# A change to a kernel

A Trainium2 kernel in Tile for eight cores. Each change is traced through the code before it is run; then its result is given, and at the end why.

## The inputs

From the reference program:

~~~python
D_MODEL = 1024
BATCH = 1
SEQ = 1024
DEPTH = 1
DEC_BATCH = 1
DEC_SEQ = 256
PAST_LEN = 128
GRID_W = 64
N_HEADS = 8
HEAD_DIM = 64
ATTN_WIDTH = N_HEADS * HEAD_DIM
CONV_WIDTH = D_MODEL - ATTN_WIDTH
WIN_H_MAX = 8
WIN_W = 16
Q_COL_BLOCK = 16
K_COL_BLOCK = Q_COL_BLOCK + WIN_W
D_FF = 2816
PROJ_WIDTH = 3 * ATTN_WIDTH + 3 * CONV_WIDTH + 2 * D_MODEL
DEEPNORM_ALPHA = (2 * DEPTH) ** 0.25
DEEPNORM_BETA = (8 * DEPTH) ** -0.25
LN_EPS = 1e-5
kernel_name = 'hybrid_natten_shortconv_deepnorm_encoder'
_first_inputs = setup_float32
_narrow_inputs = setup_float32
~~~

The reference program's inputs, by name, type and shape, before any split over the cores:

~~~text
x_prompt: bfloat16 [1, 1024, 1024]
x_sample: bfloat16 [1, 256, 1024]
w_in: bfloat16 [1, 1024, 5120]
b_in: bfloat16 [1, 5120]
attn_rpb: bfloat16 [1, 8, 15, 31]
sc_conv_w: bfloat16 [1, 3, 512]
sc_conv_b: bfloat16 [1, 512]
w_br_attn: bfloat16 [1, 512, 1024]
w_br_conv: bfloat16 [1, 512, 1024]
w_o: bfloat16 [1, 1024, 1024]
b_o: bfloat16 [1, 1024]
ln1_g: bfloat16 [1, 1024]
ln1_b: bfloat16 [1, 1024]
ffn_w_up: bfloat16 [1, 1024, 5632]
ffn_b_up: bfloat16 [1, 5632]
ffn_conv_w: bfloat16 [1, 3, 5632]
ffn_conv_b: bfloat16 [1, 5632]
ffn_w_down: bfloat16 [1, 2816, 1024]
ffn_b_down: bfloat16 [1, 1024]
ln2_g: bfloat16 [1, 1024]
ln2_b: bfloat16 [1, 1024]
~~~

## The kernel

This version passes the check below.

~~~python
import numpy as np
import concourse.bass as bass
from concourse import mybir
from concourse.masks import make_identity
BF = mybir.dt.bfloat16
F32 = mybir.dt.float32
OP = mybir.AluOpType
ACT = mybir.ActivationFunctionType
ALPHA = 2.0 ** 0.25
EPS = 1e-5
AXES = ("core_a", "core_b", "hbm")
NEG = -1e30
EARLY = 5
def input_shard_spec():
    return {
        "x_prompt": (None, AXES, None),
        "x_sample": (None, AXES, None),
        "attn_rpb": (None, AXES, None, None),
        "sc_conv_w": (None, None, AXES),
        "sc_conv_b": (None, AXES),
    }
def kernel(tc, ins, outs):
    nc = tc.nc
    pid = nc.partition_id()
    D = 1024
    KD = 8
    FF = 2816
    HT = 164
    xp = ins["x_prompt"][0]
    xs = ins["x_sample"][0]
    w_in = ins["w_in"][0]
    b_in = ins["b_in"][0]
    w_up = ins["ffn_w_up"][0]
    w_dn = ins["ffn_w_down"][0]
    qj = np.arange(64)
    js = np.clip(qj - 8, 0, 48)
    valid = (qj[None, :] >= js[:, None]) & (qj[None, :] < js[:, None] + 16)
    mask_np = np.where(valid, 0.0, NEG).astype(np.float32)
    mask_c = nc.inline_tensor(np.concatenate([mask_np, mask_np], 0), "attn_mask")
    pp = np.arange(128)
    tok_c = nc.inline_tensor(np.concatenate(
        [np.where(pp[:, None] % t == pp[None, :] % t, t / 128.0, 0.0) for t in (64, 32)], 1).astype(np.float32),
        "token_mean")
    edge_np = np.ones((8, 4), np.float32)
    edge_np[0, 0] = edge_np[0, 2] = 0.0
    edge_np[7, 1] = edge_np[7, 3] = 0.0
    edge_c = nc.inline_tensor(edge_np, "edge_mask")
    rpb_pad = nc.dram_tensor("rpb_pad", [64, 640], BF)
    from contextlib import ExitStack
    with ExitStack() as es:
        es.enter_context(tc.manual_schedule())
        P1 = es.enter_context(tc.sbuf_pool(name="p1", bufs=1))
        PE = es.enter_context(tc.sbuf_pool(name="pe", bufs=1))
        PW = es.enter_context(tc.sbuf_pool(name="pw", bufs=11))
        PR = es.enter_context(tc.sbuf_pool(name="pr", bufs=2))
        PH = es.enter_context(tc.sbuf_pool(name="ph", bufs=3))
        PS = es.enter_context(tc.psum_pool(name="ps", bufs=5))
        PT = es.enter_context(tc.psum_pool(name="pt", bufs=3))
        cursor = {"early": 0, "mid": 0, "late": 0}
        def shared(when, shape, dt, name):
            size = int(np.prod(shape[1:])) * (4 if dt == F32 else 2)
            off = cursor[when]
            cursor[when] = off + (size + 127) // 128 * 128
            return PE.tile(shape, dt, name=name, offset=off)
        def mm_bank():
            return PS.tile([128, 512], F32, name="mmb")
        def tr_bank(shape, dt):
            return PT.tile(shape, dt, name="trb")
        ident = P1.tile([128, 128], BF, name="ident")
        make_identity(nc, ident[:])
        ones = P1.tile([128, 128], BF, name="ones")
        nc.vector.memset(ones[:], 1.0 / D)
        half = P1.tile([128, 1], F32, name="half")
        nc.vector.memset(half[:], -0.5)
        ones_f = P1.tile([128, 1], F32, name="ones_f")
        nc.vector.memset(ones_f[:], 1.0)
        q = nc.gpsimd
        def wslot(shape):
            return PW.tile(shape, BF, name="wslot")
        xpn = shared("early", [128, D], BF, "xpn")
        xsn = shared("early", [32, D], BF, "xsn")
        nc.sync.dma_start(out=xpn[:], in_=xp)
        nc.sync.dma_start(out=xsn[:], in_=xs)
        rp = shared("early", [1, 640], BF, "rp")
        nc.vector.memset(rp[:], 0.0)
        rows = [shared("early", [128, 128], BF, f"rows{i}") for i in range(4)]
        for r in rows[::-1]:
            nc.vector.memset(r[:], 0.0)
        rA = shared("early", [128, 10, KD, 64], BF, "rA")
        rB = shared("early", [128, 10, KD, 64], BF, "rB")
        rS = shared("early", [128, 10, KD, 32], BF, "rS")
        nc.vector.memset(rA[:, 9], 0.0)
        nc.vector.memset(rB[:, 0], 0.0)
        nc.vector.memset(rS[:, 0:10:9], 0.0)
        wq = shared("early", [128, KD, 3, 2, 64], BF, "wq")
        w_in_k = w_in.rearrange("(k p) c -> p k c", p=128)
        for i in range(3):
            for h in range(2):
                nc.sync.dma_start(out=wq[:, :, i, h, :],
                                  in_=w_in_k[:, :, bass.ds(pid * 64 + (3 * h + i) * 512, 64)])
        Ts = shared("early", [128, 16, 64], BF, "Ts")
        Tn = shared("early", [128, 8, 64], BF, "Tn")
        q.dma_start(out=rp[:, 64:529], in_=ins["attn_rpb"][0, 0].rearrange("d c -> (d c)").unsqueeze(0))
        dummy = P1.tile([128, 4], F32, name="dummy")
        nc.scalar.activation(dummy[:, 0:1], half[:], ACT.Exp)
        junk = P1.tile([128, 512], BF, name="junk")
        nc.vector.memset(junk[:], 0.0)
        def warm(n):
            pb = mm_bank()
            for _ in range(n):
                nc.tensor.matmul(pb[:], lhsT=junk[:, 0:128], rhs=junk[:], start=True, stop=True)
        sxA = P1.tile([128, KD, 64], BF, name="sxA")
        sxB = P1.tile([128, KD, 64], BF, name="sxB")
        sxS = P1.tile([128, KD, 32], BF, name="sxS")
        xo = P1.tile([128, KD, HT], BF, name="xo")
        maskt = shared("early", [128, 64], F32, "maskt")
        pieces = [(rA[:, 1:9], sxA), (rB[:, 1:9], sxB), (rS[:, 1:9], sxS)]
        with tc.collective(replica_groups=[list(range(8))], shared_outs=[p_[0] for p_ in pieces], sems=3) as cc:
            for h in range(2):
                q.dma_start(out=rows[3][0:6, 64 * h:64 * h + 64],
                            in_=b_in[0:3072].rearrange("(g c) -> g c", g=6)[:, bass.ds(pid * 64, 64)])
            q.dma_start(out=rows[3][6:9, 64:128], in_=ins["sc_conv_w"][0])
            q.dma_start(out=rows[3][9:10, 64:128], in_=ins["sc_conv_b"][:, :])
            warm(3)
            tb = tr_bank([128, KD, 128], BF)
            for k in range(KD):
                nc.tensor.transpose(tb[:, k, :], xpn[:, k * 128:(k + 1) * 128], ident[:])
            nc.vector.tensor_copy(sxA[:], tb[:, :, 0:64])
            nc.vector.tensor_copy(sxB[:], tb[:, :, 64:128])
            tbs = tr_bank([128, KD, 32], BF)
            for k in range(KD):
                nc.tensor.transpose(tbs[:, k, :], xsn[:, k * 128:(k + 1) * 128], ident[0:32, 0:32])
            nc.vector.tensor_copy(sxS[:], tbs[:])
            incs = [cc.remote_dma_broadcast_einops(d, s_[:], remote_sem=sem, repeat="R p k t -> S p R k t")
                    for (d, s_), sem in zip(pieces, cc.sems)]
            for (d, s_), sem, inc in zip(pieces, cc.sems, incs):
                cc.wait_inc(sem, inc, acquire=[d])
        q.dma_start(out=rpb_pad[:, :], in_=rp[:].unsqueeze(1).to_broadcast([1, 64, 640]))
        nc.vector.tensor_copy(xo[:, :, 1:65], sxA[:])
        nc.vector.tensor_copy(xo[:, :, 65:129], sxB[:])
        nc.vector.tensor_copy(xo[:, :, 131:163], sxS[:])
        cw = ins["ffn_conv_w"][0]
        def rowload(tile, r0, n, src):
            q.dma_start(out=tile[r0:r0 + n, :], in_=src.rearrange("(n c) -> n c", c=128))
        rowload(rows[0], 88, 16, b_in[3072:5120])
        rowload(rows[0], 104, 8, ins["b_o"][0])
        rowload(rows[0], 112, 8, ins["ln1_g"][0])
        rowload(rows[0], 120, 8, ins["ln1_b"][0])
        rowload(rows[0], 0, 44, ins["ffn_b_up"][0])
        rowload(rows[0], 44, 44, cw[0])
        skew = bass.AP(rpb_pad, 79, [[639, 64], [31, 15], [1, 64]])
        q.dma_start(out=Ts[0:64, 0:15, :], in_=skew)
        q.dma_start(out=Ts[64:128, 1:16, :], in_=skew)
        q.dma_start(out=maskt[:], in_=mask_c[:, :])
        rowload(rows[1], 0, 44, cw[1])
        rowload(rows[1], 44, 44, cw[2])
        rowload(rows[2], 0, 44, ins["ffn_conv_b"][0])
        rowload(rows[2], 44, 8, ins["ffn_b_down"][0])
        def after_arrival(dma):
            tc.add_manual_dep(dma.ins, arrived.ins.name, mybir.DependencyInfo(
                mybir.DependencyClass.Sync, mybir.DependencyReason.DATA), reason="the all-gather goes first")
        pv = nc.vector.partition_id()
        arrived = nc.vector.tensor_copy(
            xo[:, :, 129:130], rA[:, bass.ds(pv + 2, 1), :, 0:1].rearrange("p r k t -> p (r k) t"))
        edge = P1.tile([128, 4], F32, name="edge")
        smalls = [(edge[:], edge_c[bass.ds(pid, 1), :].to_broadcast([128, 4]))]
        tok = P1.tile([128, 256], F32, name="tok")
        smalls.append((tok[:], tok_c[:, :]))
        g2 = [P1.tile([128, n], BF, name=f"g2{n}") for n in (512, 256)]
        b2 = [P1.tile([128, n], BF, name=f"b2{n}") for n in (512, 256)]
        for ts, src in ((g2, ins["ln2_g"][:, :]), (b2, ins["ln2_b"][:, :])):
            for t, n in zip(ts, (512, 256)):
                tk = n // 8
                for j in range(D // n):
                    smalls.append((t[tk * j:tk * j + tk, :], src[:, n * j:n * j + n].to_broadcast([tk, n])))
        def small():
            if smalls:
                o_, i_ = smalls.pop(0)
                nc.sync.dma_start(out=o_, in_=i_)
        wg = []
        for s in range(4):
            w = wslot([128, KD, 512])
            dma = nc.sync.dma_start(out=w[:], in_=w_in_k[:, :, 3072 + s * 512:3072 + (s + 1) * 512])
            if s == 0:
                after_arrival(dma)
            wg.append(w)
        wbr = []
        wba = ins["w_br_attn"][0].rearrange("(r p) c -> p r c", p=64)
        wbc = ins["w_br_conv"][0].rearrange("(r p) c -> p r c", p=64)
        for s in range(2):
            w = wslot([128, 8, 512])
            nc.sync.dma_start(out=w[0:64], in_=wba[:, :, s * 512:(s + 1) * 512])
            nc.sync.dma_start(out=w[64:128], in_=wbc[:, :, s * 512:(s + 1) * 512])
            small()
            wbr.append(w)
        wo = []
        w_o_k = ins["w_o"][0].rearrange("(k p) c -> p k c", p=128)
        for s in range(2):
            w = wslot([128, KD, 512])
            nc.sync.dma_start(out=w[:], in_=w_o_k[:, :, s * 512:(s + 1) * 512])
            small()
            wo.append(w)
        wu = []
        w_up_k = w_up.rearrange("(k p) c -> p k c", p=128)
        wd = []
        w_dn_k = w_dn.rearrange("(k p) c -> p k c", p=128)
        def load_up(ss, after=None):
            for s in ss:
                w = wslot([128, KD, 512])
                for h in range(2):
                    dma = nc.sync.dma_start(out=w[:, :, 256 * h:256 * h + 256],
                                            in_=w_up_k[:, :, FF * h + s * 256:FF * h + (s + 1) * 256])
                    if after is not None:
                        tc.add_manual_dep(dma.ins, after.ins.name, mybir.DependencyInfo(
                            mybir.DependencyClass.Sync, mybir.DependencyReason.DATA), reason="the all-to-all goes first")
                        after = None
                small()
                wu.append(w)
        def load_down():
            for s in range(6):
                n = 4 if s < 5 else 2
                w = wslot([128, 4, D])
                nc.sync.dma_start(out=w[:, 0:n, :], in_=w_dn_k[:, 4 * s:4 * s + n, :])
                wd.append(w)
        load_up(range(EARLY))
        warm(18)
        cols = P1.tile([128, 512], F32, name="cols")
        def columns(i):
            tb = tr_bank([128, 128], BF)
            nc.tensor.transpose(tb[:], rows[i][:], ident[:])
            nc.vector.tensor_copy(cols[:, i * 128:(i + 1) * 128], tb[:])
        columns(3)
        c_bup, c_w0, c_bg, c_bo, c_g1, c_b1 = 0, 44, 88, 104, 112, 120
        c_w1, c_w2, c_qkv, c_sc = 128, 172, 384, 390
        c_cb, c_bd = 256, 300
        def col(c):
            return cols[:, c:c + 1]
        qb = P1.tile([128, 4], F32, name="qb")
        nc.vector.memset(qb[0:64, 3:4], 0.125)
        nc.vector.memset(qb[64:128, 3:4], 1.0)
        nc.vector.tensor_scalar(qb[0:64, 0:1], cols[0:64, c_qkv:c_qkv + 1], 0.125, None, OP.mult)
        nc.vector.tensor_copy(qb[0:64, 1:3], cols[0:64, c_qkv + 1:c_qkv + 3])
        nc.vector.tensor_copy(qb[64:128, 0:3], cols[64:128, c_qkv + 3:c_qkv + 6])
        NT = 1280
        qkv = [shared("early", [128, NT], BF, f"qkv{i}") for i in range(3)]
        z = shared("early", [128, 1284], BF, "z")
        za = shared("mid", [128, 1284], BF, "za")
        for c0 in (0, 1025, 1026, 1283):
            nc.gpsimd.memset(z[64:128, c0:c0 + 1], 0.0)
        def part(ap, c):
            if c == 2:
                return ap[:, 1024:1280].rearrange("p (r t) -> p r t", t=32)
            return ap[:, 0:1024].rearrange("p (r h t) -> p r h t", h=2, t=64)[:, :, c, :]
        for c in range(3):
            src = (rA, rB, rS)[c]
            n = 512 if c < 2 else 256
            for i in range(3):
                pb = mm_bank()
                for k in range(KD):
                    nc.tensor.matmul(pb[:, 0:n], lhsT=wq[:, k, i].rearrange("p h c -> p (h c)"),
                                     rhs=src[:, 1:9, k, :], start=k == 0, stop=k == KD - 1)
                dst = part(qkv[i], c)
                sp = pb[:, 0:n].rearrange("p (r t) -> p r t", r=8)
                if i == 0:
                    nc.scalar.activation(dst, sp, ACT.Identity, bias=qb[:, 0:1], scale=qb[:, 3:4])
                elif i == 1:
                    nc.vector.tensor_scalar(dst, sp, qb[:, 1:2], None, OP.add)
                else:
                    nc.scalar.activation(dst, sp, ACT.Identity, bias=qb[:, 2:3])
            if c == 0:
                for h, n0 in ((0, 0), (1, 1)):
                    hp = slice(64 * h, 64 * h + 64)
                    mk = maskt[hp].unsqueeze(1)
                    nc.vector.tensor_tensor(Ts[hp, n0:n0 + 15], Ts[hp, n0:n0 + 15], mk.to_broadcast([64, 15, 64]), OP.add)
                    nc.vector.memset(Ts[hp, 15 * (1 - h)], 0.0)
                    nc.vector.tensor_copy(Tn[hp], Ts[hp, 3 + n0:11 + n0])
            if c == 1:
                nc.vector.tensor_copy(xo[:, :, 0:1], rB[:, bass.ds(pv, 1), :, 63:64].rearrange("p r k t -> p (r k) t"))
            if c == 2:
                nc.vector.tensor_copy(xo[:, :, 130:131], rS[:, bass.ds(pv, 1), :, 31:32].rearrange("p r k t -> p (r k) t"))
                nc.vector.tensor_copy(xo[:, :, 163:164], rS[:, bass.ds(pv + 2, 1), :, 0:1].rearrange("p r k t -> p (r k) t"))
            if c == 1:
                nc.vector.tensor_tensor(z[64:128, 1:1025], qkv[0][64:128, 0:1024], qkv[2][64:128, 0:1024], OP.mult)
        nc.vector.tensor_tensor(z[64:128, 1027:1283], qkv[0][64:128, 1024:1280], qkv[2][64:128, 1024:1280], OP.mult)
        qT, kT, vT = (t[0:64] for t in qkv)
        gbT = qkv[1][64:128]
        send = P1.tile([128, 8, HT], BF, name="send")
        recv = P1.tile([128, 8, HT], BF, name="recv")
        a2a = ExitStack()
        cc = a2a.enter_context(tc.collective(replica_groups=[list(range(8))], shared_outs=[recv[:]], sems=1))
        nc.gpsimd.memset(send[:, 0, 0:1], 0.0)
        nc.gpsimd.memset(send[:, 7, 129:130], 0.0)
        nc.gpsimd.memset(send[:, 0, 130:131], 0.0)
        nc.gpsimd.memset(send[:, 7, 163:164], 0.0)
        cs = lambda i: cols[64:128, c_sc + i:c_sc + i + 1]
        zb, ze = z[64:128], za[64:128, 1:1283]
        gp_ = nc.gpsimd
        gp_.tensor_scalar(ze, zb[:, 1:1283], cs(1), cs(3), OP.mult, OP.add)
        zt = shared("early", [128, 1284], BF, "zt")[64:128, 1:1283]
        for tap in (0, 2):
            gp_.tensor_scalar(zt, zb[:, tap:tap + 1282], cs(tap), None, OP.mult)
            gp_.tensor_tensor(ze, ze, zt, OP.add)
        gp_.tensor_tensor(send[64:128, :, 1:129], za[64:128, 1:1025].rearrange("p (s t) -> p s t", t=128),
                          gbT[:, 0:1024].rearrange("p (s t) -> p s t", t=128), OP.mult)
        gp_.tensor_tensor(send[64:128, :, 131:163], za[64:128, 1027:1283].rearrange("p (s t) -> p s t", t=32),
                          gbT[:, 1024:1280].rearrange("p (s t) -> p s t", t=32), OP.mult)
        def halos(eng, p0):
            s = send[p0:p0 + 64]
            eng.tensor_copy(s[:, 0:7, 129:130], s[:, 1:8, 1:2])
            eng.tensor_copy(s[:, 1:8, 0:1], s[:, 0:7, 128:129])
            eng.tensor_copy(s[:, 0:7, 163:164], s[:, 1:8, 131:132])
            eng.tensor_copy(s[:, 1:8, 130:131], s[:, 0:7, 162:163])
        halos(gp_, 64)
        st = P1.tile([128, 40], F32, name="st")
        gh = P1.tile([128, 16], F32, name="gh")
        tg = P1.tile([128, 16, HT], F32, name="tg")
        gates = iter(range(16))
        def gate():
            m = next(gates, None)
            if m is None:
                return
            pb = mm_bank()
            w = wg[m // 4]
            for k in range(KD):
                nc.tensor.matmul(pb[:, 0:HT], lhsT=w[:, k, (m % 4) * 128:(m % 4) * 128 + 128],
                                 rhs=xo[:, k, :], start=k == 0, stop=k == KD - 1)
            nc.scalar.activation(tg[:, m, :], pb[:, 0:HT], ACT.Tanh, bias=gh[:, m:m + 1], scale=0.5)
        Vn = shared("early", [128, 17, 64], BF, "Vn")
        groups = [(0, [128 * j for j in range(8)]), (8, [128 * j + 64 for j in range(7)]),
                  (15, [1024, 1152])]
        def v_group(base, offs):
            tb = tr_bank([128, 8, 64], BF)
            for j, o in enumerate(offs):
                nc.tensor.transpose(tb[:, j, :], vT[:, o:o + 128], ident[0:64, 0:64])
            nc.vector.tensor_copy(Vn[:, base:base + len(offs), :], tb[:, 0:len(offs), :])
        blocks = [(r, r + 1, True) for r in range(0, 16, 2)] + [(r, r + 1, False) for r in range(0, 4, 2)]
        state = {}
        def scores(n):
            i0, i1, prompt = blocks[n]
            nk = 512 if prompt else 256
            win = [min(max(i - 4, 0), 8) if prompt else 0 for i in (i0, i1)]
            tb0 = 0 if prompt else 1024
            bases = [w - i + 7 for w, i in zip(win, (i0, i1))]
            if bases[0] == bases[1]:
                assert bases[0] == 3
                table = Tn[:, 0:nk // 64, :]
            else:
                table = Ts[:, bases[0]:bases[0] + nk // 64, :]
            sb = mm_bank()
            for h, i in enumerate((i0, i1)):
                k0 = tb0 + 64 * win[h]
                nc.tensor.matmul(sb[64 * h:64 * h + 64, 0:nk], lhsT=qT[:, tb0 + 64 * i:tb0 + 64 * i + 64],
                                 rhs=kT[:, k0:k0 + nk], start=True, stop=True)
            s1 = PR.tile([128, 512], F32, name="s1")
            nm = st[:, 4 * n:4 * n + 1]
            nc.vector.tensor_tensor_reduce(s1[:, 0:nk], sb[:, 0:nk], table.rearrange("p a b -> p (a b)"),
                                           -1.0, 3e38, OP.add, OP.min, nm)
            pr = PR.tile([128, 512], BF, name="pr")
            sm = st[:, 4 * n + 1:4 * n + 2]
            nc.scalar.activation(pr[:, 0:nk], s1[:, 0:nk], ACT.Exp, bias=nm, scale=-1.0, accum_out=sm)
            state[n] = (win, nk, pr, sm)
        def normed(n):
            win, nk, pr, sm = state[n]
            rs = st[:, 4 * n + 2:4 * n + 3]
            nc.vector.reciprocal(rs, sm)
            pn = PR.tile([128, 512], BF, name="pn")
            nc.vector.tensor_scalar(pn[:, 0:nk], pr[:, 0:nk], rs, None, OP.mult)
            state[n] = (win, nk, pn)
        def turned(n):
            win, nk, pn = state[n]
            tb = tr_bank([128, 4, 128], BF)
            nch = nk // 128
            for c in range(nch):
                nc.tensor.transpose(tb[:, c, :], pn[:, c * 128:(c + 1) * 128], ident[:])
            pT = PR.tile([128, 4, 128], BF, name="pT")
            nc.vector.tensor_copy(pT[:, 0:nch, :], tb[:, 0:nch, :])
            state[n] = (win, nch, pT)
        def values(n):
            win, nch, pT = state.pop(n)
            i0, i1, prompt = blocks[n]
            yb = tr_bank([64, 128], F32)
            for h in range(2):
                for c in range(nch):
                    if not prompt:
                        vi = 15 + c
                    elif win[h] % 2 == 0:
                        vi = win[h] // 2 + c
                    else:
                        vi = 8 + (win[h] - 1) // 2 + c
                    nc.tensor.matmul(yb[:, 64 * h:64 * h + 64], lhsT=Vn[:, vi, :],
                                     rhs=pT[:, c, 64 * h:64 * h + 64], start=c == 0, stop=c == nch - 1)
            if prompt:
                nc.scalar.copy(send[0:64, i0 // 2, 1:129], yb[:])
            else:
                s0 = 4 * (i0 // 2)
                nc.scalar.copy(send[0:64, s0:s0 + 4, 131:163], yb[:].rearrange("p (s t) -> p s t", t=32))
        nb = len(blocks)
        for i in range(nb + 3):
            if i < nb:
                scores(i)
            if 1 <= i <= nb:
                normed(i - 1)
            if i < 3:
                v_group(*groups[i])
            if 1 <= i < 4:
                columns(i - 1)
            if i == 1:
                nc.vector.tensor_scalar(gh[:], cols[:, c_bg:c_bg + 16], 0.5, None, OP.mult)
            if i >= 1:
                gate()
            if 2 <= i < nb + 2:
                turned(i - 2)
            if i >= 3:
                values(i - 3)
        halos(nc.vector, 0)
        (rsem,) = cc.sems
        inc = cc.remote_dma_broadcast_einops(recv[:], send[:], remote_sem=rsem, rearrange="R p S t -> S p R t")
        cc.wait_inc(rsem, inc, acquire=[recv[:]])
        a2a.close()
        for _ in range(16):
            gate()
        xa = shared("late", [128, KD, HT], F32, "xa")
        for k in range(KD):
            nc.gpsimd.tensor_scalar(xa[:, k, :], xo[:, k, :], ALPHA, col(c_bo + k), OP.mult, OP.add)
        bup = cols[:, c_bup:c_bup + 44]
        w0 = cols[:, c_w0:c_w0 + 44]
        w2 = cols[:, c_w2:c_w2 + 44]
        vmin = shared("late", [128, HT], F32, "vmin")
        b1m = shared("late", [128, HT], BF, "b1m")
        cbias = shared("late", [128, 3, 44], F32, "cbias")
        ed = shared("late", [128, 44, 4], F32, "ed")
        ag = P1.tile([128, 16], F32, name="ag")
        em = P1.tile([128, 4], F32, name="em")
        def conv_constants():
            gp_.tensor_tensor(cbias[:, 0, :], bup, w0, OP.mult)
            gp_.tensor_tensor(cbias[:, 1, :], bup, w2, OP.mult)
            gp_.tensor_tensor(cbias[:, 2, :], bup, cols[:, c_w1:c_w1 + 44], OP.mult)
            gp_.tensor_tensor(cbias[:, 2, :], cbias[:, 2, :], cols[:, c_cb:c_cb + 44], OP.add)
            for i in range(2):
                gp_.tensor_tensor(cbias[:, 2, :], cbias[:, 2, :], cbias[:, i, :], OP.add)
            gp_.tensor_scalar(em[:], edge[:], -1.0, 1.0, OP.mult, OP.add)
            gp_.memset(vmin[:], EPS)
            gp_.memset(b1m[:], 1.0)
            for c0, st_, e0 in ((0, 163, 0), (129, 1, 1)):
                e1 = slice(e0, 4 if e0 == 0 else 3, 3 if e0 == 0 else 1)
                cc_ = slice(c0, c0 + st_ + 1, st_)
                gp_.tensor_scalar(vmin[:, cc_], em[:, e1], 1e36, EPS, OP.mult, OP.add)
                gp_.tensor_copy(b1m[:, cc_], edge[:, e1])
            gp_.tensor_scalar(b1m[:], b1m[:], col(c_b1), None, OP.mult)
            for i, side in ((0, 0), (1, 1), (2, 0), (3, 1)):
                gp_.tensor_scalar(ed[:, :, i], cbias[:, side, :], em[:, i:i + 1], None, OP.mult)
            gp_.tensor_scalar(ag[:, 0:8], cols[:, c_g1:c_g1 + 8], ALPHA, None, OP.mult)
            gp_.tensor_scalar(ag[:, 8:16], cols[:, c_b1:c_b1 + 8], ALPHA, None, OP.mult)
            gp_.tensor_tensor(ag[:, 8:16], ag[:, 8:16], cols[:, c_bd:c_bd + 8], OP.add)
        conv_constants()
        mT = shared("late", [128, KD, HT], BF, "mT")
        for m in range(8):
            pa = mm_bank()
            pc = mm_bank()
            w = wbr[m // 4]
            ms = slice((m % 4) * 128, (m % 4) * 128 + 128)
            for r in range(8):
                mm = nc.tensor.matmul(pa[:, 0:HT], lhsT=w[0:64, r, ms], rhs=recv[0:64, r, :], start=r == 0, stop=r == 7)
                nc.tensor.matmul(pc[:, 0:HT], lhsT=w[64:128, r, ms], rhs=recv[64:128, r, :], start=r == 0, stop=r == 7)
                if m == 0 and r == 0:
                    load_up(range(EARLY, 11), mm)
                    load_down()
            m1 = PR.tile([128, HT], F32, name="m1")
            m2 = PR.tile([128, HT], F32, name="m2")
            nc.vector.scalar_tensor_tensor(m1[:], tg[:, m, :], 1.0, pa[:, 0:HT], OP.add, OP.mult)
            nc.vector.scalar_tensor_tensor(m2[:], tg[:, 8 + m, :], 1.0, pc[:, 0:HT], OP.add, OP.mult)
            nc.gpsimd.tensor_tensor(mT[:, m, :], m1[:], m2[:], OP.add)
        y = shared("late", [128, KD, HT], BF, "y")
        ysq = shared("late", [128, KD, HT], BF, "ysq")
        pm = tr_bank([128, 512], F32)
        pq = tr_bank([128, 512], F32)
        nc.scalar.activation(dummy[:, 1:2], tg[:, 15, 0:1], ACT.Square)
        nc.scalar.activation(dummy[:, 2:3], dummy[:, 1:2], ACT.Sqrt)
        def mixed(pb, m):
            nc.vector.scalar_tensor_tensor(y[:, m, :], pb[:, 0:HT], 0.5, xa[:, m, :], OP.mult, OP.add)
            nc.scalar.activation(ysq[:, m, :], y[:, m, :], ACT.Square)
        def stats(k):
            nc.tensor.matmul(pm[:, 0:HT], lhsT=ones[:], rhs=y[:, k, :], start=k == 0, stop=k == KD - 1)
            nc.tensor.matmul(pq[:, 0:HT], lhsT=ones[:], rhs=ysq[:, k, :], start=k == 0, stop=k == KD - 1)
        pbs = [mm_bank() for _ in range(4)]
        for k in range(KD):
            for m in range(4):
                nc.tensor.matmul(pbs[m][:, 0:HT], lhsT=wo[0][:, k, m * 128:m * 128 + 128],
                                 rhs=mT[:, k, :], start=k == 0, stop=k == KD - 1)
        for m in range(4):
            mixed(pbs[m], m)
        for m in range(4, 8):
            pb = mm_bank()
            for k in range(KD):
                nc.tensor.matmul(pb[:, 0:HT], lhsT=wo[1][:, k, (m % 4) * 128:(m % 4) * 128 + 128],
                                 rhs=mT[:, k, :], start=k == 0, stop=k == KD - 1)
            mixed(pb, m)
            if m >= 5:
                for k in range(2 * (m - 5), 2 * (m - 4)):
                    stats(k)
        stats(6)
        stats(7)
        msq = shared("late", [128, HT], F32, "msq")
        var = shared("late", [128, HT], F32, "var")
        rstd = shared("late", [128, HT], BF, "rstd")
        nmr = shared("late", [128, HT], BF, "nmr")
        nc.scalar.activation(msq[:], pm[:, 0:HT], ACT.Square)
        nc.vector.scalar_tensor_tensor(var[:], pq[:, 0:HT], EPS, msq[:], OP.add, OP.subtract)
        warm(12)
        nc.vector.tensor_tensor(var[:], var[:], vmin[:], OP.max)
        nc.vector.reciprocal(var[:], var[:])
        nc.scalar.activation(rstd[:], var[:], ACT.Sqrt)
        nc.vector.tensor_tensor(nmr[:], pm[:, 0:HT], rstd[:], OP.mult)
        x1 = shared("late", [128, KD, HT], BF, "x1")
        xa1 = shared("late", [128, KD, HT], BF, "xa1")
        for k in range(KD):
            nc.vector.tensor_tensor(y[:, k, :], y[:, k, :], rstd[:], OP.mult)
            nc.vector.tensor_tensor(y[:, k, :], y[:, k, :], nmr[:], OP.subtract)
            if k == 0:
                nc.vector.scalar_tensor_tensor(x1[:, k, :], y[:, k, :], col(c_g1 + k), b1m[:], OP.mult, OP.add)
                continue
            if k in (3, 6):
                nc.vector.tensor_scalar(x1[:, k, :], y[:, k, :], col(c_g1 + k), col(c_b1 + k), OP.mult, OP.add)
            else:
                nc.scalar.activation(x1[:, k, :], y[:, k, :], ACT.Identity, bias=col(c_b1 + k), scale=col(c_g1 + k))
            gp_.tensor_tensor(x1[:, k, 129:131], x1[:, k, 129:131], edge[:, 1:3], OP.mult)
            gp_.tensor_tensor(x1[:, k, 0:164:163], x1[:, k, 0:164:163], edge[:, 0:4:3], OP.mult)
        nc.scalar.activation(dummy[:, 3:4], var[:, 0:1], ACT.Gelu_apprx_tanh)
        hT = shared("late", [128, 22, 162], BF, "hT")
        live = {}
        def up(m, banks, outer=None):
            w, mi = wu[m // 2], m % 2
            for gv in range(2):
                for k in range(KD) if outer is None else [outer]:
                    nc.tensor.matmul(banks[gv], lhsT=w[:, k, gv * 256 + mi * 128:gv * 256 + mi * 128 + 128],
                                     rhs=x1[:, k, :], start=k == 0, stop=k == KD - 1)
        def taps(m, banks):
            u1 = PH.tile([128, 2, 162], BF, name="u1")
            for gv in range(2):
                c = m + 22 * gv
                nc.scalar.activation(u1[:, gv, :], banks[gv][:, 1:163], ACT.Identity,
                                     bias=cbias[:, 2, c:c + 1], scale=col(c_w1 + c))
            e = ed[:, m:m + 23:22, :]
            for c0, st_, e0 in ((0, 130, 0), (127, 34, 1)):
                sl = u1[:, :, c0:c0 + st_ + 1:st_]
                gp_.tensor_tensor(sl, sl, e[:, :, e0:4:2], OP.subtract)
            live[m] = (banks, u1)
        def other_taps(m):
            banks, u1 = live[m]
            ac = PR.tile([128, 2, 162], BF, name="ac")
            h = PH.tile([128, 2, 162], BF, name="hh")
            for gv in range(2):
                c = m + 22 * gv
                nc.vector.scalar_tensor_tensor(ac[:, gv, :], banks[gv][:, 0:162], col(c_w0 + c), u1[:, gv, :],
                                               OP.mult, OP.add)
                nc.vector.scalar_tensor_tensor(h[:, gv, :], banks[gv][:, 2:164], col(c_w2 + c), ac[:, gv, :],
                                               OP.mult, OP.add)
            live[m] = h
        def glu(m):
            h = live.pop(m)
            gl = PR.tile([128, 162], BF, name="gl")
            nc.scalar.activation(gl[:], h[:, 0, :], ACT.Gelu_apprx_tanh)
            gp_.tensor_tensor(hT[:, m, :], gl[:], h[:, 1, :], OP.mult)
        first = [[mm_bank()[:, 0:HT] for _ in range(2)] for _ in range(2)]
        for k in range(KD):
            for m in range(2):
                up(m, first[m], k)
        for m in range(22 + 2):
            if m < 22:
                if m < 2:
                    banks = first[m]
                else:
                    b = mm_bank()
                    banks = [b[:, 0:HT], b[:, 256:256 + HT]]
                    up(m, banks)
                taps(m, banks)
            if 1 <= m < 23:
                other_taps(m - 1)
            if m >= 2:
                glu(m - 2)
            if 4 <= m < 4 + KD:
                for k in (m - 4,):
                    gp_.tensor_scalar(xa1[:, k, :], y[:, k, :], ag[:, k:k + 1], ag[:, 8 + k:9 + k], OP.mult, OP.add)
        o0 = outs[0][0].rearrange("(r b t) c -> t r b c", b=2, t=64)
        o1 = outs[1][0].rearrange("(r t) c -> t r c", t=32)
        groups = [(0, 64, 512, 0), (64, 64, 512, 0), (130, 32, 256, 1)]
        accs = []
        for t0, tk, n, v in groups:
            acc = tr_bank([128, n], F32)
            per = n // 128
            for k in range(KD):
                j = k // per
                nc.tensor.matmul(acc[tk * j:tk * j + tk, (k % per) * 128:(k % per) * 128 + 128],
                                 lhsT=xa1[:, k, t0 + 1:t0 + 1 + tk], rhs=ident[:],
                                 start=k % per == 0, stop=False, tile_position=(0, tk * j))
            accs.append(acc)
        outp = [wslot([128, 8, n]) for _, _, n, _ in groups]
        mvs = []
        def down(gi, ks):
            t0, tk, n, v = groups[gi]
            for k in ks:
                for j in range(D // n):
                    nc.tensor.matmul(accs[gi][tk * j:tk * j + tk, :], lhsT=hT[:, k, t0:t0 + tk],
                                     rhs=wd[k // 4][:, k % 4, j * n:(j + 1) * n],
                                     start=False, stop=k == 21, tile_position=(0, tk * j))
        epsm = P1.tile([128, 2], F32, name="epsm")
        gp_.memset(epsm[:, 0:1], 0.0)
        gp_.memset(epsm[:, 1:2], EPS)
        def moments(gi):
            bs = PH.tile([128, 6], F32, name="bs")
            mv = PH.tile([128, 2], F32, name="mv")
            nc.vector.bn_stats(bs[:], accs[gi][:])
            nc.vector.bn_aggr(mv[:], bs[:])
            nc.vector.scalar_tensor_tensor(mv[:, 1:2], mv[:, 0:1], mv[:, 0:1], mv[:, 1:2], OP.mult, OP.add)
            mvs.append(mv)
        def pooled(gi):
            t0, tk, n, v = groups[gi]
            sq = PH.tile([128, 8], F32, name="sq")
            pst = mm_bank()
            w = tok[:, 128 * v:128 * v + 128]
            nc.tensor.matmul(pst[:, 0:2], lhsT=w, rhs=epsm[:], start=True, stop=False)
            nc.tensor.matmul(pst[:, 0:2], lhsT=w, rhs=mvs[gi][:], start=False, stop=True)
            nc.vector.tensor_copy(sq[:, 0:2], pst[:, 0:2])
            nc.vector.scalar_tensor_tensor(sq[:, 2:3], sq[:, 0:1], sq[:, 0:1], sq[:, 1:2], OP.mult, OP.subtract)
            nc.vector.tensor_scalar(sq[:, 3:4], sq[:, 2:3], -1.0, EPS, OP.mult, OP.max)
            gp_.tensor_tensor(sq[:, 4:5], sq[:, 3:4], half[:], OP.pow)
            return sq
        def finish(gi, sq):
            t0, tk, n, v = groups[gi]
            t1 = shared("late", [128, n], F32, f"ln{gi}")
            nc.vector.scalar_tensor_tensor(t1[:], accs[gi][:], sq[:, 0:1], g2[v][:], OP.subtract, OP.mult)
            o = shared("late", [128, n], BF, f"o{gi}")
            nc.vector.scalar_tensor_tensor(o[:], t1[:], sq[:, 4:5], b2[v][:], OP.mult, OP.add)
            return cc.remote_dma_broadcast_einops(outp[gi][:], o[:], remote_sem=cc.sems[gi], repeat="R p c -> S p R c")
        with tc.collective(replica_groups=[list(range(8))], shared_outs=[g_[:] for g_ in outp], sems=3) as cc:
            incs = []
            down(0, range(22))
            moments(0)
            down(1, range(6))
            incs.append(finish(0, pooled(0)))
            down(1, range(6, 22))
            moments(1)
            down(2, range(10))
            sq = pooled(1)
            down(2, range(10, 22))
            incs.append(finish(1, sq))
            moments(2)
            incs.append(finish(2, pooled(2)))
            for g_, sem, inc in zip(outp, cc.sems, incs):
                cc.wait_inc(sem, inc, acquire=[g_[:]])
        for gi, (t0, tk, n, v) in enumerate(groups):
            for j in range(D // n):
                cs_ = slice(j * n, j * n + n)
                dst = o1[:, :, cs_] if v else o0[:, :, gi, cs_]
                (nc.sync if j % 2 else nc.scalar).dma_start(out=dst, in_=outp[gi][tk * j:tk * j + tk])
~~~

## The check

Each version is built for the chip and then run in the instruction-level simulator with its race detector on. The run must end, and the outputs must be finite and agree with the reference within bounds. A version can fail by a data race, a semaphore race, a deadlock, NaN or inf, wrong values, a read of memory that it has not written, or a refusal by the build. The simulator fills memory that was never written with NaN and refuses most reads of bytes that still belong to an earlier tile. Tile gives a tile its slot at its first write; tiles of one tag take their slots in the order in which the code first writes them, while other ready work may be reordered; a deadlock over slots is found when the kernel is built.

## Change 1, to the kernel above

~~~diff
--- before.py
+++ after.py
@@ -100,7 +100,16 @@
                                   in_=w_in_k[:, :, bass.ds(pid * 64 + (3 * h + i) * 512, 64)])
         Ts = shared("early", [128, 16, 64], BF, "Ts")
         Tn = shared("early", [128, 8, 64], BF, "Tn")
+        for h in range(2):
+            q.dma_start(out=rows[3][0:6, 64 * h:64 * h + 64],
+                        in_=b_in[0:3072].rearrange("(g c) -> g c", g=6)[:, bass.ds(pid * 64, 64)])
+        q.dma_start(out=rows[3][6:9, 64:128], in_=ins["sc_conv_w"][0])
+        q.dma_start(out=rows[3][9:10, 64:128], in_=ins["sc_conv_b"][:, :])
         q.dma_start(out=rp[:, 64:529], in_=ins["attn_rpb"][0, 0].rearrange("d c -> (d c)").unsqueeze(0))
+        nc.scalar.dma_start(out=rpb_pad[:, :], in_=rp[:].unsqueeze(1).to_broadcast([1, 64, 640]))
+        skew = bass.AP(rpb_pad, 79, [[639, 64], [31, 15], [1, 64]])
+        nc.scalar.dma_start(out=Ts[0:64, 0:15, :], in_=skew)
+        nc.scalar.dma_start(out=Ts[64:128, 1:16, :], in_=skew)
         dummy = P1.tile([128, 4], F32, name="dummy")
         nc.scalar.activation(dummy[:, 0:1], half[:], ACT.Exp)
         junk = P1.tile([128, 512], BF, name="junk")
@@ -116,11 +125,6 @@
         maskt = shared("early", [128, 64], F32, "maskt")
         pieces = [(rA[:, 1:9], sxA), (rB[:, 1:9], sxB), (rS[:, 1:9], sxS)]
         with tc.collective(replica_groups=[list(range(8))], shared_outs=[p_[0] for p_ in pieces], sems=3) as cc:
-            for h in range(2):
-                q.dma_start(out=rows[3][0:6, 64 * h:64 * h + 64],
-                            in_=b_in[0:3072].rearrange("(g c) -> g c", g=6)[:, bass.ds(pid * 64, 64)])
-            q.dma_start(out=rows[3][6:9, 64:128], in_=ins["sc_conv_w"][0])
-            q.dma_start(out=rows[3][9:10, 64:128], in_=ins["sc_conv_b"][:, :])
             warm(3)
             tb = tr_bank([128, KD, 128], BF)
             for k in range(KD):
@@ -135,7 +139,6 @@
                     for (d, s_), sem in zip(pieces, cc.sems)]
             for (d, s_), sem, inc in zip(pieces, cc.sems, incs):
                 cc.wait_inc(sem, inc, acquire=[d])
-        q.dma_start(out=rpb_pad[:, :], in_=rp[:].unsqueeze(1).to_broadcast([1, 64, 640]))
         nc.vector.tensor_copy(xo[:, :, 1:65], sxA[:])
         nc.vector.tensor_copy(xo[:, :, 65:129], sxB[:])
         nc.vector.tensor_copy(xo[:, :, 131:163], sxS[:])
@@ -148,14 +151,11 @@
         rowload(rows[0], 120, 8, ins["ln1_b"][0])
         rowload(rows[0], 0, 44, ins["ffn_b_up"][0])
         rowload(rows[0], 44, 44, cw[0])
-        skew = bass.AP(rpb_pad, 79, [[639, 64], [31, 15], [1, 64]])
-        q.dma_start(out=Ts[0:64, 0:15, :], in_=skew)
-        q.dma_start(out=Ts[64:128, 1:16, :], in_=skew)
-        q.dma_start(out=maskt[:], in_=mask_c[:, :])
         rowload(rows[1], 0, 44, cw[1])
         rowload(rows[1], 44, 44, cw[2])
         rowload(rows[2], 0, 44, ins["ffn_conv_b"][0])
         rowload(rows[2], 44, 8, ins["ffn_b_down"][0])
+        q.dma_start(out=maskt[:], in_=mask_c[:, :])
         def after_arrival(dma):
             tc.add_manual_dep(dma.ins, arrived.ins.name, mybir.DependencyInfo(
                 mybir.DependencyClass.Sync, mybir.DependencyReason.DATA), reason="the all-gather goes first")
@@ -229,7 +229,6 @@
             tb = tr_bank([128, 128], BF)
             nc.tensor.transpose(tb[:], rows[i][:], ident[:])
             nc.vector.tensor_copy(cols[:, i * 128:(i + 1) * 128], tb[:])
-        columns(3)
         c_bup, c_w0, c_bg, c_bo, c_g1, c_b1 = 0, 44, 88, 104, 112, 120
         c_w1, c_w2, c_qkv, c_sc = 128, 172, 384, 390
         c_cb, c_bd = 256, 300
@@ -238,9 +237,6 @@
         qb = P1.tile([128, 4], F32, name="qb")
         nc.vector.memset(qb[0:64, 3:4], 0.125)
         nc.vector.memset(qb[64:128, 3:4], 1.0)
-        nc.vector.tensor_scalar(qb[0:64, 0:1], cols[0:64, c_qkv:c_qkv + 1], 0.125, None, OP.mult)
-        nc.vector.tensor_copy(qb[0:64, 1:3], cols[0:64, c_qkv + 1:c_qkv + 3])
-        nc.vector.tensor_copy(qb[64:128, 0:3], cols[64:128, c_qkv + 3:c_qkv + 6])
         NT = 1280
         qkv = [shared("early", [128, NT], BF, f"qkv{i}") for i in range(3)]
         z = shared("early", [128, 1284], BF, "z")
@@ -259,6 +255,11 @@
                 for k in range(KD):
                     nc.tensor.matmul(pb[:, 0:n], lhsT=wq[:, k, i].rearrange("p h c -> p (h c)"),
                                      rhs=src[:, 1:9, k, :], start=k == 0, stop=k == KD - 1)
+                if c == 0 and i == 0:
+                    columns(3)
+                    nc.vector.tensor_scalar(qb[0:64, 0:1], cols[0:64, c_qkv:c_qkv + 1], 0.125, None, OP.mult)
+                    nc.vector.tensor_copy(qb[0:64, 1:3], cols[0:64, c_qkv + 1:c_qkv + 3])
+                    nc.vector.tensor_copy(qb[64:128, 0:3], cols[64:128, c_qkv + 3:c_qkv + 6])
                 dst = part(qkv[i], c)
                 sp = pb[:, 0:n].rearrange("p (r t) -> p r t", r=8)
                 if i == 0:
@@ -333,6 +334,7 @@
             for j, o in enumerate(offs):
                 nc.tensor.transpose(tb[:, j, :], vT[:, o:o + 128], ident[0:64, 0:64])
             nc.vector.tensor_copy(Vn[:, base:base + len(offs), :], tb[:, 0:len(offs), :])
+        xa = P1.tile([128, KD, HT], F32, name="xa")
         blocks = [(r, r + 1, True) for r in range(0, 16, 2)] + [(r, r + 1, False) for r in range(0, 4, 2)]
         state = {}
         def scores(n):
@@ -408,6 +410,9 @@
                 nc.vector.tensor_scalar(gh[:], cols[:, c_bg:c_bg + 16], 0.5, None, OP.mult)
             if i >= 1:
                 gate()
+            if i == 4:
+                for k in range(KD):
+                    nc.gpsimd.tensor_scalar(xa[:, k, :], xo[:, k, :], ALPHA, col(c_bo + k), OP.mult, OP.add)
             if 2 <= i < nb + 2:
                 turned(i - 2)
             if i >= 3:
@@ -419,40 +424,6 @@
         a2a.close()
         for _ in range(16):
             gate()
-        xa = shared("late", [128, KD, HT], F32, "xa")
-        for k in range(KD):
-            nc.gpsimd.tensor_scalar(xa[:, k, :], xo[:, k, :], ALPHA, col(c_bo + k), OP.mult, OP.add)
-        bup = cols[:, c_bup:c_bup + 44]
-        w0 = cols[:, c_w0:c_w0 + 44]
-        w2 = cols[:, c_w2:c_w2 + 44]
-        vmin = shared("late", [128, HT], F32, "vmin")
-        b1m = shared("late", [128, HT], BF, "b1m")
-        cbias = shared("late", [128, 3, 44], F32, "cbias")
-        ed = shared("late", [128, 44, 4], F32, "ed")
-        ag = P1.tile([128, 16], F32, name="ag")
-        em = P1.tile([128, 4], F32, name="em")
-        def conv_constants():
-            gp_.tensor_tensor(cbias[:, 0, :], bup, w0, OP.mult)
-            gp_.tensor_tensor(cbias[:, 1, :], bup, w2, OP.mult)
-            gp_.tensor_tensor(cbias[:, 2, :], bup, cols[:, c_w1:c_w1 + 44], OP.mult)
-            gp_.tensor_tensor(cbias[:, 2, :], cbias[:, 2, :], cols[:, c_cb:c_cb + 44], OP.add)
-            for i in range(2):
-                gp_.tensor_tensor(cbias[:, 2, :], cbias[:, 2, :], cbias[:, i, :], OP.add)
-            gp_.tensor_scalar(em[:], edge[:], -1.0, 1.0, OP.mult, OP.add)
-            gp_.memset(vmin[:], EPS)
-            gp_.memset(b1m[:], 1.0)
-            for c0, st_, e0 in ((0, 163, 0), (129, 1, 1)):
-                e1 = slice(e0, 4 if e0 == 0 else 3, 3 if e0 == 0 else 1)
-                cc_ = slice(c0, c0 + st_ + 1, st_)
-                gp_.tensor_scalar(vmin[:, cc_], em[:, e1], 1e36, EPS, OP.mult, OP.add)
-                gp_.tensor_copy(b1m[:, cc_], edge[:, e1])
-            gp_.tensor_scalar(b1m[:], b1m[:], col(c_b1), None, OP.mult)
-            for i, side in ((0, 0), (1, 1), (2, 0), (3, 1)):
-                gp_.tensor_scalar(ed[:, :, i], cbias[:, side, :], em[:, i:i + 1], None, OP.mult)
-            gp_.tensor_scalar(ag[:, 0:8], cols[:, c_g1:c_g1 + 8], ALPHA, None, OP.mult)
-            gp_.tensor_scalar(ag[:, 8:16], cols[:, c_b1:c_b1 + 8], ALPHA, None, OP.mult)
-            gp_.tensor_tensor(ag[:, 8:16], ag[:, 8:16], cols[:, c_bd:c_bd + 8], OP.add)
-        conv_constants()
         mT = shared("late", [128, KD, HT], BF, "mT")
         for m in range(8):
             pa = mm_bank()
@@ -470,6 +441,37 @@
             nc.vector.scalar_tensor_tensor(m1[:], tg[:, m, :], 1.0, pa[:, 0:HT], OP.add, OP.mult)
             nc.vector.scalar_tensor_tensor(m2[:], tg[:, 8 + m, :], 1.0, pc[:, 0:HT], OP.add, OP.mult)
             nc.gpsimd.tensor_tensor(mT[:, m, :], m1[:], m2[:], OP.add)
+        bup = cols[:, c_bup:c_bup + 44]
+        w0 = cols[:, c_w0:c_w0 + 44]
+        w2 = cols[:, c_w2:c_w2 + 44]
+        vmin = shared("late", [128, HT], F32, "vmin")
+        b1m = shared("late", [128, HT], BF, "b1m")
+        cbias = shared("late", [128, 3, 44], F32, "cbias")
+        ed = shared("late", [128, 44, 4], F32, "ed")
+        ag = P1.tile([128, 16], F32, name="ag")
+        em = P1.tile([128, 4], F32, name="em")
+        def conv_constants():
+            gp_.tensor_scalar(em[:], edge[:], -1.0, 1.0, OP.mult, OP.add)
+            gp_.memset(vmin[:], EPS)
+            gp_.memset(b1m[:], 1.0)
+            for c0, st_, e0 in ((0, 163, 0), (129, 1, 1)):
+                e1 = slice(e0, 4 if e0 == 0 else 3, 3 if e0 == 0 else 1)
+                cc_ = slice(c0, c0 + st_ + 1, st_)
+                gp_.tensor_scalar(vmin[:, cc_], em[:, e1], 1e36, EPS, OP.mult, OP.add)
+                gp_.tensor_copy(b1m[:, cc_], edge[:, e1])
+            gp_.tensor_scalar(b1m[:], b1m[:], col(c_b1), None, OP.mult)
+            gp_.tensor_tensor(cbias[:, 0, :], bup, w0, OP.mult)
+            gp_.tensor_tensor(cbias[:, 1, :], bup, w2, OP.mult)
+            gp_.tensor_tensor(cbias[:, 2, :], bup, cols[:, c_w1:c_w1 + 44], OP.mult)
+            gp_.tensor_tensor(cbias[:, 2, :], cbias[:, 2, :], cols[:, c_cb:c_cb + 44], OP.add)
+            for i in range(2):
+                gp_.tensor_tensor(cbias[:, 2, :], cbias[:, 2, :], cbias[:, i, :], OP.add)
+            for i, side in ((0, 0), (1, 1), (2, 0), (3, 1)):
+                gp_.tensor_scalar(ed[:, :, i], cbias[:, side, :], em[:, i:i + 1], None, OP.mult)
+            gp_.tensor_scalar(ag[:, 0:8], cols[:, c_g1:c_g1 + 8], ALPHA, None, OP.mult)
+            gp_.tensor_scalar(ag[:, 8:16], cols[:, c_b1:c_b1 + 8], ALPHA, None, OP.mult)
+            gp_.tensor_tensor(ag[:, 8:16], ag[:, 8:16], cols[:, c_bd:c_bd + 8], OP.add)
+        conv_constants()
         y = shared("late", [128, KD, HT], BF, "y")
         ysq = shared("late", [128, KD, HT], BF, "ysq")
         pm = tr_bank([128, 512], F32)
~~~

### Trace

1. The diff, hunk by hunk.
- The four loads of `rows[3]` move out of the first collective block, still on `q`, ahead of the `rp` load.
- The `rpb_pad` write and the two `skew` loads of `Ts` move from `q` to `nc.scalar`, ahead of the dummy Exp; the old copies go.
- The `maskt` load moves to after the rowloads of `rows[2]`.
- `columns(3)` and the three `qb` writes fed from `cols` move into the projection loop at `c == 0 and i == 0`.
- `xa` becomes a `P1` tile, computed on gpsimd at `i == 4` of the attention loop.
- `vmin`, `b1m`, `cbias`, `ed`, `ag`, `em` and `conv_constants()` move behind the `mT` loop, with the `em`/`vmin`/`b1m` work first. Late offsets shift.

2. `rows[3]`. `for r in rows[::-1]: nc.vector.memset(r[:], 0.0)` stands above, so the zeroing precedes the loads in trace order. Loads write rows 0:6 (both halves), 6:9 and 9:10 of columns 64:128. Tile tracks the write-after-write between vector and DMA. The first reader is the transpose in `columns(3)`, still later. Nothing in these four lines uses `cc`, so leaving the block takes away no wait that belongs to them.

3. The `rp`, `rpb_pad`, `Ts` chain. Writers of `rp`: the vector memset over 0:640, then the `q` load of 64:529. The reader is now `nc.scalar.dma_start(out=rpb_pad[:, :], in_=rp[:]...)`. That crosses from SWDGE to an HWDGE queue on a tracked tile, so a semaphore wait is generated. Are the operands legal on HWDGE? The Trainium skill page on DMA engines makes casts and accumulates SWDGE only; `rp`, `rpb_pad` and `Ts` are all BF, so no cast occurs, and the transfer is plain.

4. Is the `skew` read ordered behind the `rpb_pad` write? The same skill page says that two DMAs on one queue are not ordered, so the shared scalar queue proves nothing. The order must come from the dependency on the DRAM tensor: `bass.AP(rpb_pad, 79, ...)` names the same handle that `rpb_pad[:, :]` writes, and Tile records read-after-write by tensor access. The need for that wait also existed on `q`, where descriptors likewise pipeline. The bounds: 79 + 63*639 + 14*31 + 63 = 40833, below 64*640 = 40960. Descriptors: 64*15 = 960 runs of 128 bytes, about 60 per engine, far below 65535. The dependency on the one handle is the line that carries this; its tracking is not printed, which leaves a small doubt.

5. Can the scalar queue hang? It waits for the `rp` load and then for its own `rpb_pad` DMA; neither needs ACT compute nor a remote core. The Exp after it merely starts later. The vector engine reads `Ts` at `c == 0`, after `i = 2`, and waits on the two DMAs. Slices 0:15 and 1:16 are loaded; the memset `15 * (1 - h)` fills slot 15 for h=0 and slot 0 for h=1, so every slot is written. No cycle forms.

6. `maskt`. It is written on `q` before the projection loop is traced, and its only reader is the `mk` add at `c == 0`. Its allocation line is unmoved, so the early offsets do not change. Closed.

7. `columns(3)` in the loop. Trip c=0, i=0: eight matmuls into one of five `mmb` banks, then a transpose into a `trb` slot (three slots; the earlier users `tb` and `tbs` are already copied out), then vector writes `cols[:, 384:512]`. Next `qb[0:64,0:1]`, `qb[0:64,1:3]` and `qb[64:128,0:3]` are written, and only afterwards does the ACT Identity read `qb[:, 0:1]` and `qb[:, 3:4]`; column 3 was memset above. Trips i=1, i=2 and c=1, c=2 read columns 1 and 2, written at the first trip. `cs(i)` at 390 and above is read later by gpsimd. No reader lies between the old and new position: the zero memsets of `z` and the matmuls use neither `cols` nor `qb`. The transpose writes a different PSUM tile from the projection group, so it clears nothing there.

8. `xa` at `i == 4`. It reads `col(c_bo + k)` = columns 104 to 111, written by `columns(0)` at i=1. It reads `xo` over all 164 columns: 1:65, 65:129 and 131:163 from the sx copies, 129 from `arrived`, 0 at c=1, 130 and 163 at c=2. All precede. The operands are SBUF, so gpsimd may take them. The reader `mixed` on vector comes after the `mT` loop. The gpsimd queue at i=4 sits behind the convolution and `halos(gp_, 64)` and before the send; its inputs are local, so the send is not blocked by anything remote.

9. Space. `xa` adds 8*164*4 = 5248 bytes to `P1`, about 34 KB in all then. PE is set by early: xpn/xsn/rp/rows 6400, rA, rB, rS to 32000, wq to 38144, Ts, Tn, maskt to 41472, qkv to 49152, z, zt, Vn to about 56700. PW is 11*8192 = 90112, PR near 15000, PH near 4300. The sum is about 200 KB against roughly 213 KB; the margin exceeds 5 KiB.

10. Late offsets. mT 0..2688, vmin to 3456, b1m to 3840, cbias to 4480, ed to 5248, y to 7936, ysq to 10624, msq and var to 12160, rstd and nmr to 12928, x1 to 15616, xa1 to 18304, hT to 25472, the outputs to 33152. Who last reads the bytes beneath? mT covers xpn, xsn and mid `za` (0..2568): PE transposes at the start, and gpsimd products into `send` before the exchange. cbias and ed cover rp, whose last reader is the scalar DMA. y covers rows, last read by `columns(2)` at i=3, and rA. x1 to the outputs cover rA, rB, rS and wq, last read in the projection loop and the xo copies. All readers are traced earlier and tracked, so each first write can wait for a finished release.

11. `conv_constants()` moved. Inside: `em` before `vmin` and `ed`; `cbias[:,0/1]` before the sum and before `ed`; `edge` comes from the first `small()`. `vmin` is first read at the variance max, `b1m` at k=0 of x1, `cbias` and `ed` in `taps`, `ag` in the xa1 step. All follow the call. On gpsimd it stands behind the eight `mT` adds, whose inputs do not depend on it, so no loop arises.

12. Weighing. No certain fault appears. The riskiest new access is the scalar-queue `skew` read of `rpb_pad`, closed by the tensor dependency between the write and `bass.AP(rpb_pad, ...)`. The forecast is a pass, with a DRAM race as the residual risk.

Verdict before the run: it passes the check (chance of passing: 84 in 100).

### Result

The version passed the check.

## Why change 1 passed

A near version read memory that it had not written, or went out of bounds:

~~~text
concourse.bass_interp.WorkerFailure: Worker process crashed during simulation: 1 (exit code 1), 2 (exit code 1), 3 (exit code 1), 4 (exit code 1), 5 (exit code 1)
Worker 1 raised RuntimeError: Attempt to read data for sbuf tensor cols_299 (id: 49) accessed memory that's uninitialized
(The other workers' errors are in this exception's `raised`, and on stderr.)
~~~

From that version to this one:

~~~diff
--- before.py
+++ after.py
@@ -336,6 +336,4 @@
             nc.vector.tensor_copy(Vn[:, base:base + len(offs), :], tb[:, 0:len(offs), :])
         xa = P1.tile([128, KD, HT], F32, name="xa")
-        for k in range(KD):
-            nc.gpsimd.tensor_scalar(xa[:, k, :], xo[:, k, :], ALPHA, col(c_bo + k), OP.mult, OP.add)
         blocks = [(r, r + 1, True) for r in range(0, 16, 2)] + [(r, r + 1, False) for r in range(0, 4, 2)]
         state = {}
@@ -413,4 +411,7 @@
             if i >= 1:
                 gate()
+            if i == 4:
+                for k in range(KD):
+                    nc.gpsimd.tensor_scalar(xa[:, k, :], xo[:, k, :], ALPHA, col(c_bo + k), OP.mult, OP.add)
             if 2 <= i < nb + 2:
                 turned(i - 2)
~~~

The place most likely to break was the moved `xa` loop. It reads `col(c_bo + k)`, that is `cols` columns 104 to 111. These lie in the first 128 columns, which only `columns(0)` writes, through `nc.vector.tensor_copy(cols[:, i * 128:(i + 1) * 128], tb[:])`. That call is traced in the attention loop by `if 1 <= i < 4: columns(i - 1)`, so at `i == 1`. The guard `if i == 4:` puts the eight `xa` operations after it in trace order, so the read depends on a recorded write.

The near version had the same loop directly behind `xa = P1.tile(...)`, before the attention loop. At that point only `columns(3)` had been traced, covering columns 384 to 511. Columns 104 to 111 had no writer yet, so there was no earlier write to wait for. Its message names exactly this tensor: "sbuf tensor cols_299" with memory "that's uninitialized". The two hunks between the versions move only this loop.

The rule comes from the code and the message: a tracked read waits for writes traced before it, not for one traced later. In the kernel before the change the loop stood after the attention loop, so after `columns(0)`, and that order protected it.

On a chip. No chip run of this version is shown, and a pass in the simulator leaves that open.

The trace in hindsight. The forecast was right. Step 8 decided it: it names columns 104 to 111 and their writer `columns(0)` at i=1.

Step 8 is false in "its inputs are local, so the send is not blocked by anything remote": `xo` columns 0, 129, 130 and 163 are copied from `rA`, `rB` and `rS`, which peers fill. The send also needs those buffers through the projections.

Step 10's offsets hold on a recount: y ends at 7936 and ysq at 10624; hT takes 22*162*2 = 7128 bytes, padded to 7168, and ends at 25472; the outputs add 3072 + 3072 + 1536 = 7680 and end at 33152.

The pass settles step 4's doubt about `rpb_pad` in the simulator only.

To carry over. When a computation is moved earlier in a Tile kernel, find for each operand slice, not just each tensor, the traced line that writes those columns, and check that it still precedes the read.
